# A trunk of feed-forward, gated convolution and RWKV layers with norms

A Trainium2 kernel in Tile, and a series of changes to it. Each change is traced through the code, then its result is given.

The kernel holds 256 tokens of width 1024 in `self.x` and runs feed-forward, convolution and RWKV blocks on them, with weights split into high and low float32r parts so that three matmuls form each product. The RWKV block cuts the tokens into four chunks of 64 and handles 256 channels per `q`; `front`, `inverse`, `chain` and `finish` are generators whose steps the strings in `score` and `end` interleave with weight loads and filler matmuls. The state passes from chunk to chunk in `hvu` tiles through the PSUM region `ps[re, 3]`. Tile inserts the waits and assigns the slots, while `keep_in_program_order` fixes the order of loads and chosen matmuls, and `manual_schedule` fixes the order of ScalarE and VectorE work in the scored part.

## The inputs

The reference program's inputs, by name, type and shape:

~~~text
x: float32 [1, 256, 1024]
norm_g: float32 [2, 3, 1024]
final_g: float32 [1024]
ffn_w_gu: float32 [2, 2, 1024, 5632]
ffn_w_d: float32 [2, 2, 2816, 1024]
conv_w_in: float32 [1, 1024, 3072]
conv_w: float32 [1, 3, 1024]
conv_w_out: float32 [1, 1024, 1024]
rwkv_mu: float32 [1, 6, 1024]
rwkv_w_rkv: float32 [1, 3, 1024, 1024]
rwkv_w0: float32 [1, 1024]
rwkv_w1: float32 [1, 1024, 64]
rwkv_w2: float32 [1, 64, 1024]
rwkv_a0: float32 [1, 1024]
rwkv_a1: float32 [1, 1024, 64]
rwkv_a2: float32 [1, 64, 1024]
rwkv_g1: float32 [1, 1024, 160]
rwkv_g2: float32 [1, 160, 1024]
rwkv_k_k: float32 [1, 1024]
rwkv_k_a: float32 [1, 1024]
rwkv_r_k: float32 [1, 16, 64]
rwkv_ln_w: float32 [1, 1024]
rwkv_ln_b: float32 [1, 1024]
rwkv_w_o: float32 [1, 1024, 1024]
rwkv_v0: float32 [0, 1024]
rwkv_v1: float32 [0, 1024, 32]
rwkv_v2: float32 [0, 32, 1024]
~~~

## The kernel

This version passes the check below. Parts that the changes do not touch are left out, as marked.

~~~python
from collections import deque
from contextlib import ExitStack, contextmanager, nullcontext
from types import SimpleNamespace
import concourse.bass as bass
import concourse.tile as tile
from concourse import mybir
from concourse._compat import with_exitstack
from concourse.masks import make_identity
F32 = mybir.dt.float32
F32R = mybir.dt.float32r
AF = mybir.ActivationFunctionType
ALU = mybir.AluOpType
AX = mybir.AxisListType
T = 256
D = 1024
F = 2816
H = 16
KT = D // 128
FT = F // 128
KAPPA = 0.6065306597126334
class Trunk:
    def __init__(self, ctx, tc, bufs):
        self.tc, self.nc = tc, tc.nc
        nc = tc.nc
        self.const = ctx.enter_context(tc.tile_pool(name="const", bufs=1))
        self.rwp = ctx.enter_context(tc.tile_pool(name="rwp", bufs=1))
        self.front = ctx.enter_context(tc.tile_pool(name="front", bufs=1))
        self.dram = ctx.enter_context(tc.tile_pool(name="dram", bufs=1, space=bass.MemoryType.DRAM))
        self.parts, self.to_part, self.to_split, self.to_store = {}, deque(), deque(), deque()
        self.trp = ctx.enter_context(tc.tile_pool(name="trp", bufs=2, space=bass.MemoryType.PSUM))
        self.turn = False
        self.raw_bufs, self.hi_bufs, self.lo_bufs = bufs
        self.fixed = self.const.tile([128, 1298], F32, name="fixed")
# ... lines 34 to 36 left out
        self.x = self.const.tile([128, 2, D], F32, name="x")
        self.nhalf = self.fixed_cols(8)
        nc.gpsimd.memset(self.nhalf, -0.5)
    def load(self, dst, src):
        return self.tc.keep_in_program_order(self.nc.sync.dma_start(dst, src))
    def mm(self, out, lhsT, rhs):
        self.tc.keep_in_program_order(self.nc.tensor.matmul(out, lhsT, rhs, start=True, stop=True))
    def tp(self, out, in_):
        self.tc.keep_in_program_order(self.nc.tensor.transpose(out=out, in_=in_, identity=self.ident))
    def fixed_cols(self, n):
        c0 = self.fixed_used
        self.fixed_used += n
        return self.fixed[:, c0:c0 + n]
    @contextmanager
    def wide_weights(self):
        with self.tc.tile_pool(name="wp", bufs=1, reuse_waits="tile") as self.wp:
            yield
    @contextmanager
    def banks(self, **bufs):
        with self.tc.tile_pool(name="ps", bufs=1, space=bass.MemoryType.PSUM, reuse_waits="tile") as ps:
            self.ps, self.bank_bufs = ps, bufs
            self.mm_tags = deque(bufs)
            yield
    def bank(self, tag, name=None):
        if tag in ("pair0", "pair1"):
            return self.pair[:, int(tag[-1])]
        return self.ps.tile([128, 512], F32, tag=tag, name=name or tag, bufs=self.bank_bufs[tag])
    def mm_bank(self, name):
        self.mm_tags.rotate(-1)
        return self.bank(self.mm_tags[-1], name)
    def tr_bank(self, name):
        return self.trp.tile([128, 512], F32, tag="tr", name=name, bufs=2)
    def weights(self, src, shape, name, between=()):
        nc = self.nc
        raw = self.wp.tile(shape, F32, tag="raw", name="raw_" + name, bufs=self.raw_bufs)
        hi = self.wp.tile(shape, F32R, tag="whi", name="hi_" + name, bufs=self.hi_bufs)
        lo = self.wp.tile(shape, F32R, tag="wlo", name="lo_" + name, bufs=self.lo_bufs)
        n = shape[1] // (len(between) + 1)
        for i in range(len(between) + 1):
            ks = slice(i * n, i * n + n)
            if isinstance(src, tuple):
                self.load(raw[:, ks, 0], src[0][:, ks])
                self.load(raw[:, ks, 1], src[1][:, ks])
            else:
                self.load(raw[:, ks], src[:, ks])
            if i < len(between):
                between[i]()
            nc.scalar.copy(hi[:, ks], raw[:, ks])
            nc.vector.tensor_tensor(lo[:, ks], raw[:, ks], hi[:, ks].bitcast(F32), ALU.subtract)
        return hi, lo
    def product(self, out, xh, xl, wh, wl, start, stop, keep=lambda z: z):
        mm = self.nc.tensor.matmul
        keep(mm(out, xh, wh, start=start, stop=False))
        keep(mm(out, xh, wl, start=False, stop=False))
        keep(mm(out, xl, wh, start=False, stop=stop))
    def split(self, hi, lo, src, keep=lambda z: z):
        keep(self.nc.scalar.copy(hi, src))
        keep(self.nc.vector.tensor_tensor(lo, src, hi.bitcast(F32), ALU.subtract))
    def wide(self, shape, name, tag="xg", bufs=3):
        return self.front.tile(shape, F32, name=name, tag=tag, bufs=bufs)
    def bcast_row(self, row, name):
        g = self.wide([128, D], name, "g", 1)
        for h in range(2):
            hs = slice(h * 512, h * 512 + 512)
            self.load(g[:, hs], row[hs].partition_broadcast(128))
        return g
    def halves(self, t):
        nc, pool = self.nc, self.front
        junk = self.wide([128, D], "junk")
        ss = pool.tile([128, 3], F32, name="ss", tag="ss", bufs=2)
        used = []
        def half(h, c0=0, n=512):
            hs = slice(h * 512 + c0, h * 512 + c0 + n)
            i = len(used)
            used.append(nc.scalar.activation(junk[:, hs], self.x[:, t, hs], AF.Square, accum_out=ss[:, i:i + 1]))
        def rstd():
            ms = pool.tile([128, 2], F32, name="ms", tag="ms", bufs=2)
            if len(used) == 3:
                nc.vector.tensor_tensor(ss[:, 0:1], ss[:, 0:1], ss[:, 1:2], ALU.add)
            n = len(used) - 1
            nc.vector.tensor_scalar(ms[:, 0:1], ss[:, 0:1], 1.0 / D, 1e-5, op0=ALU.mult, op1=ALU.add)
            nc.vector.scalar_tensor_tensor(ms[:, 1:2], ss[:, n:n + 1], 1.0 / D, ms[:, 0:1], ALU.mult, ALU.add)
            rs = pool.tile([128, 1], F32, name="rs", tag="rs", bufs=4)
            self.last_rs = nc.gpsimd.tensor_tensor(rs, ms[:, 1:2], self.nhalf[:, 0:1], ALU.pow)
            return rs
        return half, rstd
    def norm_T(self, g, first=None):
        nc = self.nc
        xh = self.front.tile([128, KT, T], F32R, name="xh")
        xl = self.front.tile([128, KT, T], F32R, name="xl")
# ... lines 127 to 149 left out
    def norm_out(self, g_row, out):
# ... lines 151 to 153 left out
        def step(t, h, c0=0, n=512):
            if h == 0:
                now["sq"] = *self.halves(t), self.wide([128, D], "y")
            half, rstd, y = now["sq"]
            half(h, c0, n)
            hs = slice(h * 512 + c0, h * 512 + c0 + n)
            nc.vector.tensor_tensor(y[:, hs], self.x[:, t, hs], g[:, hs], ALU.mult)
            if h * 512 + c0 + n == D:
                rs = rstd()
                nc.vector.tensor_scalar(y[:, 0:512], y[:, 0:512], rs, None, op0=ALU.mult)
                nc.scalar.activation(y[:, 512:D], y[:, 512:D], AF.Copy, scale=rs)
                for i in range(2):
                    hs = slice(i * 512, i * 512 + 512)
                    nc.sync.dma_start(out[0, t * 128:t * 128 + 128, hs], y[:, hs])
        return step, None
    def norm_rows(self):
        nc = self.nc
        now, xn = {}, {}
        after = SimpleNamespace(first=None, late=deque())
        after.ready = [self.narrow(("k", 0, i), "k") for i in range(3)]
        def turn(t):
            out = []
            for h in range(2):
                out.append(self.tr_bank("hT"))
                for j in range(4):
                    nc.tensor.transpose(out=out[h][:, j * 128:(j + 1) * 128],
                                        in_=xn[t][:, h * 512 + j * 128:h * 512 + (j + 1) * 128], identity=self.ident)
            return out
        def step(t, h, c0=0, n=512):
            if h == 0:
                now["sq"] = self.halves(t)
            half, rstd = now["sq"]
            half(h)
            if h == 1:
                rs = rstd()
                xn[t] = self.wide([128, D], "xn")
                for i in range(2):
                    hs = slice(i * 512, i * 512 + 512)
                    nc.vector.tensor_scalar(xn[t][:, hs], self.x[:, t, hs], rs, None, op0=ALU.mult)
            if t == 1 and h == 0:
                after.banks = turn(0)
        after.turn = turn
        return step, after
    def project_out(self, ah, al, kt, w_out, alpha, groups, step, out, beside=True, kc=2):
        nc = self.nc
        acc = [[self.mm_bank(f"acc{t}{h}") for h in range(2)] for t in range(2)]
        k0, posts = 0, deque()
        keep = lambda z: z
        for n in groups:
            if beside:
                self.part_some(1)
            ws = [self.weights(w_out[(k0 + kc * i) * 128:(k0 + kc * i + kc) * 128, :].rearrange("(k p) n -> p k n", p=128),
                               [128, kc, D], "o") for i in range(n)]
            last = k0 + kc * n == kt
            if last:
                keep = self.tc.keep_in_program_order
                if out is not None and out.first:
                    out.ready.append(out.first())
            for t in range(2):
                for h in range(2):
                    fine = out is None and t == h == 1
                    ts, size = slice(t * 128, t * 128 + 128), 256 if fine and last else 512
                    for c in range(0, 512, size):
                        hs = slice(h * 512 + c, h * 512 + c + size)
                        ps = (self.mm_bank(f"acc{c}") if fine and last else acc[t][h])[:, 0:size]
                        for k in range(k0, k0 + kc * n):
                            (wh, wl), j = ws[(k - k0) // kc], (k - k0) % kc
                            self.product(ps, ah[:, k, ts], al[:, k, ts], wh[:, j, hs], wl[:, j, hs],
                                         k == (k0 if fine and last else 0),
                                         k == kt - 1 or fine and k == kt - kc * groups[-1] - 1, keep)
                        if last or fine and k0 + kc * n == kt - kc * groups[-1]:
                            xs = self.x[:, t, hs]
                            nc.vector.scalar_tensor_tensor(xs, ps, alpha, xs, ALU.mult, ALU.add)
                        if last:
                            posts.append(step(t, h, c, size))
                    if last:
                        for _ in range(t + (t > h)):
                            post = posts.popleft()
                            if post:
                                post()
            k0 += kc * n
        if out is not None and posts[-1]:
            out.late.extend((lambda: None, posts.pop()))
    def ffn_weights(self, w_gu, c=0, kh=0, between=()):
        between = between or (lambda: None,) * (c == 0 and kh == 1)
        wv = w_gu.rearrange("(k p) f -> p k f", p=128)
        return self.weights(tuple(wv[:, 4 * kh:4 * kh + 4, u * F + c * 256:u * F + c * 256 + 256] for u in range(2)),
                            [128, 4, 2, 256], "gu", between)
    def conv_weights(self, w_in, c=0, kh=0):
        between = (lambda: None,) * (c == 0 and kh == 1)
        wv = w_in.rearrange("(k p) f -> p k f", p=128)[:, 4 * kh:4 * kh + 4]
        if c < 4:
            return self.weights(tuple(wv[:, :, u * D + c * 256:u * D + c * 256 + 256] for u in (1, 2)),
                                [128, 4, 2, 256], "ci", between)
        return self.weights(wv[:, :, c * 512 - 4 * 512:c * 512 - 3 * 512], [128, 4, 512], "ci")
    def inner_part(self, normed, ps, ws, t, ks, keep):
        wh, wl = (z.rearrange("p k u f -> p k (u f)") if len(z.shape) == 4 else z for z in ws)
        ts = slice(t * 128, t * 128 + 128)
        for k in ks:
            self.product(ps, normed.xh[:, k, ts], normed.xl[:, k, ts], wh[:, k % 4], wl[:, k % 4],
                         k == 0, k == KT - 1, keep)
    def inner(self, normed, name, weights, c):
        ps = [self.mm_bank(f"{name}{t}") for t in range(2)]
        keep = self.tc.keep_in_program_order if c == 0 else lambda z: z
        for kh in range(2):
            ws = normed.ready.popleft() if normed.ready else weights(c, kh)
            for t in range(2):
                for k in range(4 * kh, 4 * kh + 4, 2):
                    self.inner_part(normed, ps[t], ws, t, range(k, k + 2), keep)
                    if normed.late:
# ... lines 264 to 267 left out
    def ffn(self, normed, w_gu, w_d, follow, beside=True, first=0):
        nc, tc = self.nc, self.tc
        with tc.tile_pool(name="ffn", bufs=1, side="right", reuse_waits="tile") as pool, \
                (nullcontext() if normed.ps else self.banks(mm=6)):
            rstd = normed.rstd
            ah = pool.tile([128, FT, T], F32R, name="ah")
            al = pool.tile([128, FT, T], F32R, name="al")
            if normed.ps:
                normed.ready.extend(self.ffn_weights(w_gu, 1, kh) for kh in range(2))
            for c in range(FT // 2):
# ... lines 278 to 282 left out
                for t in range(2):
                    s = pool.tile([128, 256], F32, name="s", tag="s", bufs=2)
# ... lines 285 to 287 left out
                    a = pool.tile([128, 256], F32, name="a", tag="a", bufs=2)
# ... lines 289 to 296 left out
    def conv(self, normed, w_in, cw, w_out, follow):
        nc, tc = self.nc, self.tc
        with tc.tile_pool(name="conv", bufs=1, reuse_waits="tile") as pool, self.banks(mm=6):
            rstd = normed.rstd
            uh = pool.tile([128, KT, T], F32R, name="uh")
            ul = pool.tile([128, KT, T], F32R, name="ul")
            cT = pool.tile([128, KT, T], F32, name="cT")
            project = lambda c: self.inner(normed, "ci", lambda c, kh: self.conv_weights(w_in, c, kh), c)
            for c in range(4):
# ... lines 306 to 308 left out
                for t in range(2):
                    s = pool.tile([128, 256], F32, name="s", tag="s", bufs=2)
                    nc.scalar.activation(s, ps[t][:, 0:256], AF.Copy, scale=rstd[t])
                    z = pool.tile([128, 256], F32, name="z", tag="z", bufs=2)
# ... lines 313 to 323 left out
            for c in range(2):
                self.part_some(1)
                ps = project(4 + c)
                b = pool.tile([128, 2, 512], F32, name="b", tag="b", bufs=2)
                for t in range(2):
                    nc.scalar.activation(b[:, t], ps[t], AF.Copy, scale=rstd[t])
                for i in range(2):
# ... lines 331 to 337 left out
                    u = pool.tile([128, 2, T], F32, name="u", tag="u", bufs=2)
# ... lines 339 to 356 left out
    def wkv_constants(self):
        nc = self.nc
        sel = nc.gpsimd.affine_select
        def tri(op):
            m = self.fixed_cols(64)
            nc.gpsimd.memset(m, 1.0)
            for e in range(2):
                r = slice(64 * e, 64 * e + 64)
                sel(out=m[r], in_=m[r], pattern=[[1, 64]], base=0, channel_multiplier=-1, compare_op=op, fill=0.0)
            return m
        self.masks = self.fixed[:, self.fixed_used:self.fixed_used + 128]
        self.strict = tri(ALU.is_gt)
        self.incl = tri(ALU.is_ge)
        self.eye = self.fixed_cols(64)
        nc.gpsimd.tensor_tensor(self.eye, self.incl, self.strict, ALU.subtract)
        self.lev = {}
        for l in (1, 2, 4, 8, 16):
            self.lev[l] = m = self.fixed_cols(64)
            nc.gpsimd.memset(m, 0.0)
            for e in range(2):
                r = slice(64 * e, 64 * e + 64)
                me = m[r]
                v = me.rearrange("p (b h r) -> p b h r", h=2, r=l)[:, :, 0]
                nc.gpsimd.memset(v, 1.0)
                nb = 32 // l
                sel(out=v, in_=v, pattern=[[-2 * l, nb], [0, l]], base=-l, channel_multiplier=1,
                    compare_op=ALU.is_ge, fill=0.0)
                sel(out=v, in_=v, pattern=[[2 * l, nb], [0, l]], base=2 * l - 1, channel_multiplier=-1,
                    compare_op=ALU.is_ge, fill=0.0)
                sel(out=me, in_=me, pattern=[[-1, 64]], base=0, channel_multiplier=1,
                    compare_op=ALU.not_equal, fill=1.0)
        self.cum = self.fixed_cols(128)
        nc.gpsimd.memset(self.cum, 0.0)
        for e in range(2):
            r = slice(64 * e, 64 * e + 64)
            nc.gpsimd.tensor_copy(self.cum[r, r], self.incl[r])
        pt = self.tr_bank("count")
        ones = self.fixed_cols(8)
        nc.gpsimd.memset(ones, 1.0)
        nc.tensor.matmul(pt[:, 0:8], self.cum, ones, start=True, stop=True)
        self.decay = self.fixed_cols(8)
        for i, (m, a) in enumerate(((-KAPPA / 2, 0.0), (KAPPA / 2, 0.0), (-KAPPA / 2, KAPPA / 2))):
            nc.vector.tensor_scalar(self.decay[:, i:i + 1], pt[:, i:i + 1], m, a, op0=ALU.mult, op1=ALU.add)
    def wkv_static(self, pool):
        nc = self.nc
        self.xfix, self.p32 = [], []
        for i in range(2):
            xfix = pool.tile([128, 4, 2, 64], F32, name=f"xfix{i}")
            p32 = pool.tile([128, 4, 64], F32, name=f"p32{i}")
            for z in (xfix[:, :, 0], xfix[:, :, 1], p32):
                nc.gpsimd.tensor_copy(z, self.eye.unsqueeze(1).broadcast_to([128, 4, 64]))
            self.xfix.append(xfix)
            self.p32.append(p32)
    @staticmethod
    def tokens(z, c, e):
        return z[64 * c:64 * c + 64].rearrange("p (q e j) -> p q e j", e=2, j=64)[:, :, e]
    def wkv_inverse(self, pool, u, par, duo):
# ... lines 414 to 418 left out
        def ready(l):
            old = by2(x1[:, :, 1]) if l == 1 else src[:, :, :, 1]
            xr = pool.tile([128, 4, 2, 64], F32, name=f"xr{par}", bufs=1) if l > 1 else x1
            def rest():
                if l > 1:
                    n = 2 if l < 32 else 1
                    nc.scalar.copy(xr.rearrange("p (c q) i m -> p c q i m", c=2)[:, :, :, 0:n], src[:, :, :, 0:n])
            if l < 32:
                pb = pool.tile([128, 4, 64], F32, name=f"pb{par}", bufs=1)
                nc.vector.transpose(by2(pb), old)
                rest()
                nc.vector.tensor_tensor(pb, pb, all4(self.lev[l]), ALU.mult)
            else:
                pb = p32
                for e in range(2):
                    lo, hi = slice(64 * e, 64 * e + 32), slice(64 * e + 32, 64 * e + 64)
                    nc.vector.transpose(by2(pb)[hi, :, :, 0:32], old[lo, :, :, 32:64])
                rest()
            return pb, xr
        pb, xr = ready(1)
        yield
        for l in (1, 2, 4, 8, 16, 32):
            n = 2 if l < 32 else 1
            for q in range(2):
                for c in range(2):
                    for e in range(2):
                        to = e ^ (c if 1 < l < 32 else 0)
                        re, out = slice(64 * e, 64 * e + 64), slice(64 * to, 64 * to + 64)
                        i = 2 * c + q
                        self.mm(src[out, c, q, 0:n], pb[re, i], xr[re, i, 0:n])
            yield
            if l < 32:
                pb, xr = ready(2 * l)
            else:
                u["tt"] = pool.tile([128, 2, 2, 64], F32, name="tt", bufs=2)
                nc.scalar.copy(u["tt"], src[:, :, :, 0])
            yield
    def wkv_chunk(self, pool, u, c, first, nxt, y):
        nc = self.nc
        ar, bkt, br, tt, hvu, pc = u["ar"], u["bkt"], u["br"], u["tt"], u["hvu"][c], u["pc"][:, :, c]
        if first:
            for e in range(2):
                nc.gpsimd.memset(hvu[64 * e:64 * e + 64, :, e], 0.0)
        ps = self.bank("ch").rearrange("p (i q m) -> p i q m", i=4, q=2)
        both = [(p, e, slice(64 * e, 64 * e + 64), slice(64 - 64 * e, 128 - 64 * e)) for p in range(2) for e in range(2)]
        halves = both[0:2]
        for p, e, re, ro in both:
            self.mm(ps[re, 0, p], ar[:, c, p, e, 0], hvu[:, p, e])
        for p, e, re, ro in both:
            self.mm(ps[ro, 2, p], ar[:, c, p, e, 1], hvu[:, p, e])
        yield
        rc = pool.tile([128, 2, 64], F32, name="rc", bufs=1)
        nc.scalar.copy(rc, ps[:, 0])
        yield
        for p, e, re, ro in both:
            self.mm(ps[re, 1, p], tt[re, c, p], rc[re, p])
        keeps = nxt is not None and not first
        for _, e, re, ro in halves if keeps else ():
            self.tc.keep_in_program_order(nc.tensor.matmul(ps[re, 3], self.eye[re], hvu[re, :, e], start=True, stop=False))
        yield
        for _, e, re, ro in halves:
            (nc.vector.tensor_copy, nc.scalar.copy)[e](hvu[re, :, e], ps[re, 1])
        for _, e, re, ro in halves:
            nc.scalar.copy(self.tokens(y, c, e), ps[ro, 2])
        yield
        if nxt is not None:
            for p, e, re, ro in both:
                self.tc.keep_in_program_order(nc.tensor.matmul(ps[re, 3, p], bkt[:, c, p, e], hvu[:, p, e],
                                                               start=not keeps, stop=not keeps or p == 1))
        for p, e, re, ro in both:
            self.mm(ps[ro, 0, p], br[re, c, p], hvu[re, p, e])
        yield
        if nxt is not None:
            for _, e, re, ro in halves:
                nc.vector.tensor_tensor(nxt[re, :, e], ps[re, 3], pc[re].unsqueeze(2).broadcast_to([64, 2, 64]), ALU.mult)
        for _, e, re, ro in halves:
            yv = self.tokens(y, c, e)
            nc.vector.tensor_tensor(yv, ps[ro, 0], yv, ALU.add)
        yield
    def part_later(self, key, src):
        self.to_part.append((key, src))
    def part_some(self, n):
        nc = self.nc
        while self.to_store:
            key, hl = self.to_store.popleft()
            self.parts[key] = self.dram.tile([128, 2, 512], F32, name="parts_%d" % len(self.parts))
            self.load(self.parts[key], hl)
        while self.to_split:
            key, hl = self.to_split.popleft()
            hi, lo = hl[:, 0].bitcast(F32R), hl[:, 1]
            nc.scalar.copy(hi, lo)
            nc.vector.tensor_tensor(lo.bitcast(F32R), lo, hi.bitcast(F32), ALU.subtract)
            self.to_store.append((key, hl))
        for _ in range(min(n, len(self.to_part))):
            key, src = self.to_part.popleft()
            hl = self.part_tile("hl_p")
            raw = hl[:, 1]
            self.load(raw.rearrange("p (k n) -> p k n", k=2) if len(src.shape) == 3 else raw, src)
            self.to_split.append((key, hl))
    def part_tile(self, name):
        return self.rwp.tile([128, 2, 512], F32, tag="hl", name=name, bufs=8)
    def narrow(self, key, name):
        hl = self.part_tile("hl_" + name)
        self.load(hl, self.parts[key])
        return hl[:, 0].bitcast(F32R), hl[:, 1].bitcast(F32R)
# ... lines 524 to 541 left out
    def rwkv(self, normed, g, mu, wa1, prm, follow, w_gu, ctx):
# ... lines 543 to 545 left out
        with tc.tile_pool(name="rwkv", bufs=1, side="right", reuse_waits="tile") as cp:
            xs = {n: [cp.tile([128, KT, T], F32R, name=f"x{n}{p}") for p in "hl"] for n in "rv"}
            xs["k"] = [self.front.tile([128, KT, T], F32R, name="x" + p) for p in "hl"]
            gT = cp.tile([128, 2, T], F32, name="gT")
            g2 = self.wide([128, D], "g2a", "g", 1), cp.tile([128, 256], F32, name="g2b")
            rows = {}
            def row_tile(q, *names):
                tl = self.wide([128, len(names), 256], "rows")
                for i, n in enumerate(names):
                    self.load(tl[:, i], prm[n][q * 256:q * 256 + 256].partition_broadcast(128))
                    rows[q, n] = tl[:, i]
            def row_loads():
                row_tile(0, "k_k", "k_a", "r_k")
                row_tile(0, "ln_w", "ln_b")
                self.load(g2[0], prm["g2"][0:128])
                for j in range(4):
                    self.load(g2[1][32 * j:32 * j + 32], prm["g2"][128:160, 256 * j:256 * j + 256])
            lora = []
            for n in "wa":
                lT = cp.tile([65, T], F32, name=n + "T")
                o = cp.tile([65, D], F32, name=n + "2")
                lora.append((lT, o))
            krv = {}
            def project(q, n, bank, keep=lambda z: z):
                xh, xl = xs[n]
                at = {}
                def run(k0, ws):
# ... lines 573 to 582 left out
                    if k0 == KT - 2:
                        krv[q, n] = cp.tile([128, 2, 256], F32, name="p" + n, bufs=3 if n == "v" else 2)
# ... lines 585 to 588 left out
            with tc.tile_pool(name="rwkvA", bufs=1, reuse_waits="tile") as pool, self.banks(mm=6):
                P = [p for q in (1, 2, 3) for n in "krv" for p in project(q, n, "pj", self.tc.keep_in_program_order)]
                loaded = {}
                def ahead():
                    for i in range(4):
                        loaded[i] = [self.narrow(P[i][0][0], "n")]
# ... lines 595 to 598 left out
            def first_weights():
                for kh in range(2):
                    parts = [cp.tile([128, 4, 2, 256], F32, name=f"w{kh}{p}", tag=f"x{'rv'[kh]}{p}") for p in "hl"]
                    first.append([z.bitcast(F32R) for z in parts])
                    for k in (0, 2):
                        for u in range(2):
                            yield ("gu", 4 * kh + k, u), [z[:, k:k + 2, u] for z in parts]
            ctx.enter_context(self.banks(ch=1, fin=1, pj=2))
            self.pair = self.ps.tile([128, 2, 512], F32, name="pair", bufs=1)
            with tc.tile_pool(name="rwkvB", bufs=1, reuse_waits="tile") as pool:
# ... lines 609 to 611 left out
    def rwkv_inputs(self, pool, normed, g, mu, wa1, prm, xs, lora, gT, project, row_loads, ahead):
        nc = self.nc
        hT = pool.tile([128, KT, T + 1], F32, name="hT")
# ... lines 615 to 620 left out
        xx = pool.tile([128, KT, T], F32, name="xx")
        def here(t, banks):
            for h, pt in enumerate(banks):
                for j in range(4):
                    k, out = 4 * h + j, slice(1 + t * 128, 129 + t * 128)
                    if h + t < 2:
                        nc.scalar.activation(hT[:, k, out], pt[:, j * 128:j * 128 + 128], AF.Copy, scale=g[:, k:k + 1])
                    else:
                        nc.vector.tensor_scalar(hT[:, k, out], pt[:, j * 128:j * 128 + 128], g[:, k:k + 1], None,
                                                op0=ALU.mult)
        def less(t):
            ts = slice(t * 128, t * 128 + 128)
            nc.vector.tensor_tensor(xx[:, :, ts], hT[:, :, ts], h0[:, :, ts], ALU.subtract)
        def adapt(t, ks):
            for k in ks:
                for i, w in enumerate(wa1[k // 4]):
                    t0 = t * 128 + 1 - i
                    keep(nc.tensor.matmul(wa[:, t * 128:t * 128 + 128], w[:, k % 4], hT[:, k, t0:t0 + 128],
                                          start=i + k == 0, stop=i == 1 and k == KT - 1))
        def mix(i, k0, n):
            m = pool.tile([128, n, T], F32, name="xs", bufs=3)
            for k in range(k0, k0 + n):
                nc.vector.scalar_tensor_tensor(m[:, k - k0], xx[:, k], mu[:, i, k:k + 1], h0[:, k],
                                               ALU.mult, ALU.add)
            return m
        wg = pool.tile([128, KT, 256], F32, name="l5")
        pg = [self.mm_bank("l") for _ in range(2)]
        def gate_weights():
            self.load(wg[:, :, 0:160], prm["g1"].rearrange("(k p) n -> p k n", p=128))
            for j in range(1, 4):
                nc.gpsimd.tensor_copy(wg[:, :, 128 + 32 * j:160 + 32 * j], wg[:, :, 128:160])
        def gate():
            for k0 in range(0, KT, 2):
                m = mix(5, k0, 2)
                for j in range(2):
                    for i, z in enumerate(pg):
                        keep(nc.tensor.matmul(z[:, 0:T], wg[:, k0 + j, i * 128:i * 128 + 128], m[:, j], start=k0 + j == 0,
                                              stop=k0 + j == KT - 1))
# ... lines 659 to 664 left out
        def weights(m):
            if m < len(steps):
                ws.append([self.narrow(z, steps[m][1]) for z in steps[m][2]])
# ... lines 668 to 702 left out
    def rwkv_heads(self, pool, prm, krv, lora, gT, g2, rows, row_tile, P, loaded, follow,
                   first_weights, first):
        nc = self.nc
        tt, stt = nc.vector.tensor_tensor, nc.vector.scalar_tensor_tensor
        hd = lambda z: z.rearrange("p (h j) -> p h j", j=64)
        bc = lambda z: z.unsqueeze(2).broadcast_to([128, 4, 64])
        T2 = lambda name, b=1: pool.tile([128, 256], F32, name=name, bufs=b)
        s4 = lambda name, b=2: pool.tile([128, 4], F32, name=name, bufs=b)
        us, o = [], {}
        keep = self.tc.keep_in_program_order
        def front(n):
            q, t = divmod(n, 2)
            ts, cs = slice(t * 128, t * 128 + 128), slice(q * 256, q * 256 + 256)
            u = dict(bon=s4("bon", 4), hvu=[])
            us.append(u)
            k, r = (krv[q, i][:, t] for i in "kr")
            P, iP, PP, kk, b, am, rt = (T2(i) for i in ("P", "iP", "PP", "kk", "b", "am", "rt"))
            sa = pool.tile([128, 2, 256], F32, name="sa")
            z = self.tr_bank("z").rearrange("p (i n) -> p i n", i=2)
            for i, (lT, w2) in enumerate(lora):
                self.mm(z[:, i], lT[:, ts], w2[:, cs])
            yield
            nc.gpsimd.tensor_tensor(kk, k, rows[q, "k_k"], ALU.mult)
            nc.scalar.activation(sa, z, AF.Tanh, scale=0.5)
            yield
            s, a = sa[:, 0], sa[:, 1]
            nc.scalar.activation(b, kk, AF.Square)
            stt(am, a, 1.0, rows[q, "k_a"], ALU.subtract, ALU.mult)
            stt(am, am, 2.0, k, ALU.add, ALU.mult)
            yield
            cp = self.tr_bank("cum")
            self.mm(cp[:, 0:256], self.cum, s)
            yield
            ss, rn = s4("ss4"), s4("rn4")
            nc.vector.tensor_reduce(ss, hd(b), AX.X, ALU.add)
            nc.vector.tensor_scalar(ss, ss, 1e-24, None, op0=ALU.max)
            nc.gpsimd.tensor_tensor(rn, ss, self.nhalf[:, 0:4], ALU.pow)
            yield
# ... lines 741 to 757 left out
            ar = u["ar"] = pool.tile([128, 2, 2, 2, 2, 64], F32, name="ar", bufs=3)
            bkt = u["bkt"] = pool.tile([128, 2, 2, 2, 64], F32, name="bkt", bufs=3)
            br = u["br"] = pool.tile([128, 2, 2, 64], F32, name="br", bufs=3)
            bk = pool.tile([128, 2, 2, 2, 64], F32, name="bk")
# ... lines 762 to 778 left out
            gb, gk = (z.rearrange("p (c q s t) -> p c q s t", c=2, q=2, s=2)
                      for z in (self.tr_bank("G0"), self.tr_bank("G1")))
            own = [(e, slice(64 * e, 64 * e + 64), slice(64 - 64 * e, 128 - 64 * e)) for e in range(2)]
            for c in range(2):
                for p in range(2):
                    for e, re, ro in own:
                        self.mm(gb[re, c, p], bk[re, c, p, 0], ar[re, c, p, e])
                    for e, re, ro in own:
                        self.mm(gk[ro, c, p], bk[re, c, p, 1], ar[re, c, p, e])
            yield
            nc.vector.copy_predicated(x0, by4(self.strict).bitcast(mybir.dt.uint32), f(gb[:, :, :, 0]))
# ... lines 790 to 792 left out
            nc.vector.tensor_tensor(f(br), f(gb[:, :, :, 1]), by4(self.incl), ALU.mult)
            yield
            for e, re, ro in own:
                nc.vector.tensor_tensor(ar[ro, :, :, e].rearrange("p c q s t -> p (c q) (s t)"),
                                        gk[ro].rearrange("p c q s t -> p (c q) (s t)"), by4(self.masks[ro], 128), ALU.mult)
                for c in range(2):
                    nc.scalar.copy(bkt[re, c, :, e], self.tokens(b, c, e))
                    nc.scalar.copy(bkt[ro, c, :, e], self.tokens(iP, c, e))
                yield
            cp = self.tr_bank("PT")[:, 0:256]
            for p in range(2):
                self.tp(cp[:, p * 128:p * 128 + 128], P[:, p * 128:p * 128 + 128])
            u["pc"] = s4("pc", 3).rearrange("p (q c) -> p q c", q=2)
            nc.scalar.copy(u["pc"], cp.rearrange("p (q c s) -> p q c s", q=2, c=2)[:, :, :, 63])
            nc.vector.tensor_reduce(u["bon"], hd(am), AX.X, ALU.add)
            nc.vector.tensor_scalar(u["bon"], u["bon"], 0.5, None, op0=ALU.mult)
            yield
        def inverse(n):
            q, t = divmod(n, 2)
            for i, _ in enumerate(self.wkv_inverse(pool, us[n], n % 2, self.pair[:, :, 0:256])):
                if i in (6, 8):
                    c = i // 2 - 3
                    h = pool.tile([128, 2, 2, 64], F32, name="hvu", bufs=6)
                    for e in range(2):
                        nc.scalar.copy(h[64 - 64 * e:128 - 64 * e, :, e], self.tokens(krv[q, "v"][:, t], c, e))
                    us[n]["hvu"].append(h)
                yield
        def chain(n):
            u = us[n]
            u["y"] = T2("y", 2)
            for c in range(2):
                nxt = u["hvu"][1] if c == 0 else us[n + 1]["hvu"][0] if n % 2 == 0 else None
                yield from self.wkv_chunk(pool, u, c, n % 2 == 0 and c == 0, nxt, u["y"])
        def finish(n):
            q, t = divmod(n, 2)
            ts, cs = slice(t * 128, t * 128 + 128), slice(q * 256, q * 256 + 256)
            u, v, y = us[n], krv[q, "v"][:, t], us[n]["y"]
            s1, s2, rn = s4("s1"), s4("s2"), s4("rn4b")
            bv = T2("bv")
            nc.vector.tensor_reduce(s1, hd(y), AX.X, ALU.add)
            stt(hd(y), bc(s1), -1.0 / 64, hd(y), ALU.mult, ALU.add)
            yield
            nc.scalar.activation(bv, y, AF.Square)
            yield
            nc.vector.tensor_reduce(s2, hd(bv), AX.X, ALU.add)
            nc.vector.tensor_scalar(s2, s2, 1.0 / 64, 64e-5, op0=ALU.mult, op1=ALU.add)
            nc.gpsimd.tensor_tensor(rn, s2, self.nhalf[:, 0:4], ALU.pow)
            nc.gpsimd.tensor_tensor(hd(bv), hd(v), bc(u["bon"]), ALU.mult)
            nc.gpsimd.tensor_tensor(bv, bv, rows[q, "ln_b"], ALU.add)
            yield
            gp = self.bank("fin", "g")[:, 0:256]
            qs = slice(32 * q, 32 * q + 32)
            keep(nc.tensor.matmul(gp, gT[:, 0, ts], g2[0][:, cs], start=True, stop=False))
            keep(nc.tensor.matmul(gp, gT[qs, 1, ts], g2[1][qs], start=False, stop=True))
            yield
            tt(hd(y), hd(y), bc(rn), ALU.mult)
            tt(y, y, rows[q, "ln_w"], ALU.mult)
            yield
            tt(y, y, bv, ALU.add)
            tt(y, y, gp, ALU.mult)
            yield
            if t == 0:
                o[q] = [pool.tile([128, 2, T], F32R, name="o" + p, bufs=3) for p in "hl"]
            pt = self.bank("fin", "oT").rearrange("p (k t) -> p k t", k=4)[:, 0:2]
            for j in range(2):
                self.tp(pt[:, j], y[:, j * 128:(j + 1) * 128])
            yield
            self.split(o[q][0][:, :, ts], o[q][1][:, :, ts], pt)
            yield
        def out_steps(q, order, banks=("pj",), step=None):
            ws = {}
            def run(t, h, new):
# ... lines 865 to 880 left out
        O = [out_steps(q, by_h) for q in range(3)]
# ... lines 882 to 888 left out
        def feed():
            if done[0] >= len(P):
                for j, z in enumerate(first_weights):
                    sources.insert(2 * j, (None, *z))
            while sources and (done[1] < 8 or sources[0][2]):
                i, key, to = sources.popleft()
                if to:
                    for j in range(2):
                        self.load(to[j], self.parts[key][:, j].rearrange("p (k n) -> p k n", k=2))
                else:
                    loaded.setdefault(i, []).append(self.narrow(key, "n"))
                    done[1] += 1
        def filler():
            if now:
                src, run = now.pop()
                next(run)
                done[0] += 1
                done[1] -= (2, 1, 0)[len(src)]
            else:
                src, run = todo.popleft()
                run = run(loaded.pop(done[0], []))
                next(run)
                now.append((src, run))
        now = []
        score = (
            'FFF',
            '***LFFFFF****FLFFFF***FLF****LFFF***FLFF****FL',
            'I*FFILFFFII**FFLFII**FFILIFF*LkFIIF**FFLIIFFF**L',
            'I*FCFIFL*CFFICCIL*F*FICFFICFICLCFILCIFFICFF*FLIICCFFF**L',
            'I*FCFIFL**CNFFICNCINL**F*FICFFICFNICLNCFINLkCIFFINCFF**NFLIICCFFF**L',
            'I*FCFIFL*CNFFICNCINL**F*FICFFICFNICLNCFINLCIFFINCFF*NFLIICCFFF**Lw',
            'I*FCFIFL**CNFFICNCINL**F*FICFFICFNICLNCFINLkCIFFINCFF**NFLIICCFFF**L',
            'IFCFIFL*CNFFICNCINL*FFICFFICFNICLNCFINLCIFFINCFF*NFLIICCFFF*Lw',
            'I**FCFIFCLNFFICNICN**FLFF**ICICNFIFCFLCNINF**LCIFICFF**NFNLIICC**L',
            'ICI*CLICNNICN**LICICNILCCNINL*CIICN*NLIICC*Lw',
            'CCL*CNNC*NLC*C*LNCCN*NLCC*NNL*CC*L',
        )
        fronts = (step for n in range(8) for step in front(n))
        feed()
        for _ in score[0]:
            next(fronts)
        with self.tc.manual_schedule(engines={mybir.EngineType.Activation, mybir.EngineType.DVE}):
            for n, order in zip(range(-2, 8), score[1:]):
                steps = dict(F=fronts, C=chain(n) if n >= 0 else None, N=finish(n - 1) if n >= 1 else None,
                             I=us[n + 1]["inv"] if -1 <= n < 7 else None)
                for i in order:
# ... lines 935 to 940 left out
                    elif i == "w":
                        row_tile(n // 2, "ln_w", "ln_b")
                    else:
                        next(steps[i])
        after.ps = [self.bank(tag, f"gu{t}") for t, tag in enumerate(("pair0", "pair1"))]
        def inner(t, k):
            self.inner_part(after, after.ps[t], first[k // 2], t, range(2 * k, 2 * k + 2), keep)
        post = lambda: posts.popleft()()
        last = finish(7)
        end = 'NN*N**LLL**L*L*L*LLL**PNLNP01NNN2ooooP3P4567'
        for i in end:
            if i == "N":
                next(last)
            elif i == "P":
                post()
            elif i == "*":
                if len(todo) > 2 or now:
                    filler()
            elif i == "o":
                filler()
            elif i == "L":
                feed()
            else:
                inner(*divmod(int(i), 4))
        self.mm_tags = deque(("ch", "fin", "pj", "pj", "pair0", "pair1"))
        return after
@with_exitstack
# ... lines 968 to 970 left out
    def before(emit, then):
        emit()
        return then()
    fw = lambda i, j: lambda: k.ffn_weights(ffn_w_gu[i, j])
    def load_x(t, h):
        hs = slice(h * 512, h * 512 + 512)
        k.load(k.x[:, t, hs], x[0, t * 128:t * 128 + 128, hs])
# ... lines 978 to 1013 left out
_INS = ['x', 'norm_g', 'final_g', 'ffn_w_gu', 'ffn_w_d', 'conv_w_in', 'conv_w', 'conv_w_out', 'rwkv_mu', 'rwkv_w_rkv',
        'rwkv_w0', 'rwkv_w1', 'rwkv_w2', 'rwkv_a0', 'rwkv_a1', 'rwkv_a2', 'rwkv_g1', 'rwkv_g2', 'rwkv_k_k', 'rwkv_k_a',
        'rwkv_r_k', 'rwkv_ln_w', 'rwkv_ln_b', 'rwkv_w_o']
def kernel(**inputs):
# ... lines 1018 to 1022 left out
    for name in _INS:
        a = np.ascontiguousarray(inputs[name])
        arrays[f"in_{name}_dram"] = a
        args.append(nc.dram_tensor(f"in_{name}_dram", a.shape, mybir.dt.from_np(a.dtype), kind="ExternalInput").ap())
    args.append(nc.dram_tensor("out_0_dram", (1, T, D), F32, kind="ExternalOutput").ap())
# ... lines 1028 to 1032 left out
~~~

## The check

Each version is built for the chip and then run in the instruction-level simulator with its race detector on. The run must end, and the outputs must be finite and agree with the reference within bounds. A version can fail by a data race (a PSUM bank conflict among them), a semaphore race, a deadlock, NaN or inf, wrong values, a read of memory that it has not written, or a refusal by the build. The simulator fills memory that was never written with NaN and refuses most reads of bytes that still belong to an earlier tile. Tile gives a tile its slot at its first write; tiles of one tag take their slots in the order in which the code first writes them, while other ready work may be reordered; a deadlock over slots is found when the kernel is built.

## Change 1, to the kernel above

~~~diff
--- before.py
+++ after.py
@@ -469,12 +469,13 @@
         yield
         rc = pool.tile([128, 2, 64], F32, name="rc", bufs=1)
         nc.scalar.copy(rc, ps[:, 0])
+        if nxt is not None and not first:
+            hp = pool.tile([128, 2, 64], F32, name="hp", bufs=1)
+            for _, e, re, ro in halves:
+                nc.gpsimd.tensor_tensor(hp[re], hvu[re, :, e], pc[re].unsqueeze(2).broadcast_to([64, 2, 64]), ALU.mult)
         yield
         for p, e, re, ro in both:
             self.mm(ps[re, 1, p], tt[re, c, p], rc[re, p])
-        keeps = nxt is not None and not first
-        for _, e, re, ro in halves if keeps else ():
-            self.tc.keep_in_program_order(nc.tensor.matmul(ps[re, 3], self.eye[re], hvu[re, :, e], start=True, stop=False))
         yield
         for _, e, re, ro in halves:
             (nc.vector.tensor_copy, nc.scalar.copy)[e](hvu[re, :, e], ps[re, 1])
@@ -483,8 +484,7 @@
         yield
         if nxt is not None:
             for p, e, re, ro in both:
-                self.tc.keep_in_program_order(nc.tensor.matmul(ps[re, 3, p], bkt[:, c, p, e], hvu[:, p, e],
-                                                               start=not keeps, stop=not keeps or p == 1))
+                self.mm(ps[re, 3, p], bkt[:, c, p, e], hvu[:, p, e])
         for p, e, re, ro in both:
             self.mm(ps[ro, 0, p], br[re, c, p], hvu[re, p, e])
         yield
~~~

The change removes the identity matmul that put `hvu[re, :, e]` into `ps[re, 3]`, makes the `bkt` matmul a single complete group, and has GpSimd write `hvu` times `pc` into a new tile `hp`. Two things are to be checked: whether the value written to `nxt` still includes the earlier state scaled by `pc`, and whether `hp` reads `hvu[re, :, e]` before `ps[re, 1]` is copied over it.

In the kernel, `self.eye[re]` times `hvu[re, :, e]` starts `ps[re, 3]`, and the `bkt` products add to it through `start=not keeps`. The change leaves `self.mm(ps[re, 3, p], bkt[:, c, p, e], hvu[:, p, e])`, which overwrites, and by that step `hvu[re, :, e]` holds `ps[re, 1]` instead of the state. The line that writes `nxt` is untouched: it multiplies `ps[re, 3]` by `pc` and takes no `hp` operand. So `nxt` receives the chunk's own update without the carried state.

The GpSimd instruction that fills `hp` is written two steps before the copies into `hvu[re, :, e]`, and Tile orders a later write behind an earlier read of the same bytes. `hp` therefore holds the right product, but nothing in `wkv_chunk` reads it.

Each `q` has four chunks of 64 tokens, and the dropped term belongs to the second and third, 8 of 16 calls. The state entering the third chunk lacks what was carried from the first, and that entering the fourth lacks what was carried from the first two, so tokens 128 to 255 come out wrong.

Verdict: it gives wrong values.

Result: the version gave wrong values.

~~~text
output 0 (1, 256, 1024): relative error 1.906e-01 (under 2e-2 is asked for); farthest at (0, 197, 317): 25.483070373535156 for -11.190446853637695
~~~

## Change 2, to the kernel above

~~~diff
--- before.py
+++ after.py
@@ -203,7 +203,7 @@
             if beside:
                 self.part_some(1)
             ws = [self.weights(w_out[(k0 + kc * i) * 128:(k0 + kc * i + kc) * 128, :].rearrange("(k p) n -> p k n", p=128),
-                               [128, kc, D], "o") for i in range(n)]
+                               [128, kc, D], "o", (lambda: None,) * (out is None and k0 + kc * n == kt)) for i in range(n)]
             last = k0 + kc * n == kt
             if last:
                 keep = self.tc.keep_in_program_order
@@ -235,12 +235,12 @@
         if out is not None and posts[-1]:
             out.late.extend((lambda: None, posts.pop()))
     def ffn_weights(self, w_gu, c=0, kh=0, between=()):
-        between = between or (lambda: None,) * (c == 0 and kh == 1)
+        between = between or (lambda: None,) * (c + kh == 1)
         wv = w_gu.rearrange("(k p) f -> p k f", p=128)
         return self.weights(tuple(wv[:, 4 * kh:4 * kh + 4, u * F + c * 256:u * F + c * 256 + 256] for u in range(2)),
                             [128, 4, 2, 256], "gu", between)
     def conv_weights(self, w_in, c=0, kh=0):
-        between = (lambda: None,) * (c == 0 and kh == 1)
+        between = (lambda: None,) * (c + kh == 1)
         wv = w_in.rearrange("(k p) f -> p k f", p=128)[:, 4 * kh:4 * kh + 4]
         if c < 4:
             return self.weights(tuple(wv[:, :, u * D + c * 256:u * D + c * 256 + 256] for u in (1, 2)),
@@ -442,8 +442,7 @@
             for q in range(2):
                 for c in range(2):
                     for e in range(2):
-                        to = e ^ (c if 1 < l < 32 else 0)
-                        re, out = slice(64 * e, 64 * e + 64), slice(64 * to, 64 * to + 64)
+                        re, out = slice(64 * e, 64 * e + 64), slice(64 * (e ^ c), 64 * (e ^ c) + 64)
                         i = 2 * c + q
                         self.mm(src[out, c, q, 0:n], pb[re, i], xr[re, i, 0:n])
             yield
@@ -477,7 +476,7 @@
             self.tc.keep_in_program_order(nc.tensor.matmul(ps[re, 3], self.eye[re], hvu[re, :, e], start=True, stop=False))
         yield
         for _, e, re, ro in halves:
-            (nc.vector.tensor_copy, nc.scalar.copy)[e](hvu[re, :, e], ps[re, 1])
+            nc.scalar.copy(hvu[re, :, e], ps[re, 1])
         for _, e, re, ro in halves:
             nc.scalar.copy(self.tokens(y, c, e), ps[ro, 2])
         yield
@@ -716,7 +715,8 @@
             u = dict(bon=s4("bon", 4), hvu=[])
             us.append(u)
             k, r = (krv[q, i][:, t] for i in "kr")
-            P, iP, PP, kk, b, am, rt = (T2(i) for i in ("P", "iP", "PP", "kk", "b", "am", "rt"))
+            P, PP, kk, am, rt = (T2(i) for i in ("P", "PP", "kk", "am", "rt"))
+            iP, b = (T2(i, 2) for i in ("iP", "b"))
             sa = pool.tile([128, 2, 256], F32, name="sa")
             z = self.tr_bank("z").rearrange("p (i n) -> p i n", i=2)
             for i, (lT, w2) in enumerate(lora):
@@ -796,10 +796,10 @@
                 nc.vector.tensor_tensor(ar[ro, :, :, e].rearrange("p c q s t -> p (c q) (s t)"),
                                         gk[ro].rearrange("p c q s t -> p (c q) (s t)"), by4(self.masks[ro], 128), ALU.mult)
                 for c in range(2):
-                    nc.scalar.copy(bkt[re, c, :, e], self.tokens(b, c, e))
-                    nc.scalar.copy(bkt[ro, c, :, e], self.tokens(iP, c, e))
+                    self.load(bkt[re, c, :, e], self.tokens(b, c, e))
+                    self.load(bkt[ro, c, :, e], self.tokens(iP, c, e))
                 yield
-            cp = self.tr_bank("PT")[:, 0:256]
+            cp = self.bank("fin", "PT")[:, 0:256]
             for p in range(2):
                 self.tp(cp[:, p * 128:p * 128 + 128], P[:, p * 128:p * 128 + 128])
             u["pc"] = s4("pc", 3).rearrange("p (q c) -> p q c", q=2)
@@ -814,7 +814,7 @@
                     c = i // 2 - 3
                     h = pool.tile([128, 2, 2, 64], F32, name="hvu", bufs=6)
                     for e in range(2):
-                        nc.scalar.copy(h[64 - 64 * e:128 - 64 * e, :, e], self.tokens(krv[q, "v"][:, t], c, e))
+                        self.load(h[64 - 64 * e:128 - 64 * e, :, e], self.tokens(krv[q, "v"][:, t], c, e))
                     us[n]["hvu"].append(h)
                 yield
         def chain(n):
@@ -912,16 +912,16 @@
         now = []
         score = (
             'FFF',
-            '***LFFFFF****FLFFFF***FLF****LFFF***FLFF****FL',
-            'I*FFILFFFII**FFLFII**FFILIFF*LkFIIF**FFLIIFFF**L',
-            'I*FCFIFL*CFFICCIL*F*FICFFICFICLCFILCIFFICFF*FLIICCFFF**L',
-            'I*FCFIFL**CNFFICNCINL**F*FICFFICFNICLNCFINLkCIFFINCFF**NFLIICCFFF**L',
-            'I*FCFIFL*CNFFICNCINL**F*FICFFICFNICLNCFINLCIFFINCFF*NFLIICCFFF**Lw',
-            'I*FCFIFL**CNFFICNCINL**F*FICFFICFNICLNCFINLkCIFFINCFF**NFLIICCFFF**L',
-            'IFCFIFL*CNFFICNCINL*FFICFFICFNICLNCFINLCIFFINCFF*NFLIICCFFF*Lw',
-            'I**FCFIFCLNFFICNICN**FLFF**ICICNFIFCFLCNINF**LCIFICFF**NFNLIICC**L',
-            'ICI*CLICNNICN**LICICNILCCNINL*CIICN*NLIICC*Lw',
-            'CCL*CNNC*NLC*C*LNCCN*NLCC*NNL*CC*L',
+            '**F*FFFL***FFLFF*FF***FL**F*FLFF****LFF*FF*L*',
+            'FIFIF*F*IFL**IFF*FL*IILF*FIILFF*kFIIF**FLFIIFFLF*',
+            'I*FCFIFL*CFICLF*I*CFFICFFIL*CFICICFILCFI*CFFF*FLIILCCF*',
+            'FFFI*FFCLC*NFI*FCNCILIN*F*FICFFICFNICLNCFINLkCIFINCFF*F**NFLIICCFFF*L',
+            'FI*CLFIFFCNFI*CNCIN**LF*FICFFIFCNICLNCILNFCIFINFCFF**NFLIICCFFF*Lw',
+            '*IFCFI*CNFLNFFICCIN*L**FFICFFICICLFNCNLINFkCIFFINC*FF*F*NLICICFFFL',
+            '*IFFIC*LCFIFNCNC*INF*L*FFICFFICFILFNCNCNLCIIFIFCNFFF*ICCLNLwI',
+            'FFF*I*FCFIFC*LNFICNIF*CN**FLFFICICNFIFCFLNINCI*LCFFICFLF**NI*ICN*CL',
+            'FICI*CNNIC*LLICN*I*CICNILCCNINL*CIINCN*L*IICCLw',
+            'CNCL*NCC*NL*CC*LNNCNC*LCC*NNL*CC*L',
         )
         fronts = (step for n in range(8) for step in front(n))
         feed()
@@ -947,7 +947,7 @@
             self.inner_part(after, after.ps[t], first[k // 2], t, range(2 * k, 2 * k + 2), keep)
         post = lambda: posts.popleft()()
         last = finish(7)
-        end = 'NN*N**LLL**L*L*L*LLL**PNLNP01NNN2ooooP3P4567'
+        end = 'NN*N**LLL***L*L*LLLL*N*PLNPN01NN2ooooP3P4567'
         for i in end:
             if i == "N":
                 next(last)
~~~

The change rewrites `score` and `end`, moves the `bkt` and `hvu` copies to `self.load`, puts `PT` in `fin`, double-buffers `iP` and `b`, applies `e ^ c` at every level, and splits more weight loads. Two things are to be checked: whether each `fin` tile can be released before the next of `PT`, `g` and `oT` needs it, and whether the program-ordered loads never wait on work behind them.

`self.banks(ch=1, fin=1, pj=2)` gives `fin` one slot. `finish` has eight steps: `g` is written at the fourth and last read at the sixth, `oT` is written at the seventh and read by `self.split` at the eighth. The 152 `F`s make 19 steps per front, and `PT` is the nineteenth. Before the row for `n = 3` stand 3+19+19+17+21+19 = 98 `F`s, so its sixteenth `F` emits front 5's `PT`. That row contains `INC*FF*F*NL`: seventh `N`, sixteenth `F`, eighth `N`.

Under `manual_schedule`, ScalarE keeps written order, so the copy into `u["pc"]`, which reads `PT`, precedes the copy in `split`. `PT` waits for `oT`'s slot, `oT` is held until `split` runs, `split` stands behind the `u["pc"]` copy, and that copy waits for `PT`.

The loads stall with it: program-ordered products behind `PT` keep the eight `hl` slots, so the next `self.narrow` gets none. Front 6's `Square` of `kk` is behind the same copy, so front 7's `kk` finds its only slot held.

Verdict: it deadlocks.

Result: the version deadlocked.

~~~text
DeadlockException: Deadlock detected!
Tile kk_7819 (needed by I-7828, InstTensorTensor from kernel.py::725) is waiting for a slot of tag 'kk' (without tag= or offset=, a tile's tag is its name) of pool 'rwkvB' (bufs=1); all of that tag's slots are held by kk_7506.
Tile hl_n_7485 (needed by I-7486, InstDMACopy from kernel.py::41) is waiting for a slot of tag 'hl' of pool 'rwp' (bufs=8); all of that tag's slots are held by hl_n_6865, hl_n_6966, hl_n_6968, hl_n_7142, hl_n_7191, hl_n_7250, hl_n_7371, hl_n_7483.
Tile PT_7466 (needed by I-7467, InstMatmult from kernel.py::45) is waiting for a slot of tag 'fin' of pool 'ps' (bufs=1); all of that tag's slots are held by oT_7437.
If the tiles on a line above must be live at the same time, raise bufs= for their tag or give some of them another tag.
[cut]
~~~

## Change 3, to the kernel above

~~~diff
--- before.py
+++ after.py
@@ -203,7 +203,7 @@
             if beside:
                 self.part_some(1)
             ws = [self.weights(w_out[(k0 + kc * i) * 128:(k0 + kc * i + kc) * 128, :].rearrange("(k p) n -> p k n", p=128),
-                               [128, kc, D], "o") for i in range(n)]
+                               [128, kc, D], "o", (lambda: None,) * (out is None and k0 + kc * n == kt)) for i in range(n)]
             last = k0 + kc * n == kt
             if last:
                 keep = self.tc.keep_in_program_order
~~~

The change passes one empty `between` callback to `weights` for the last group of `project_out` when `out is None`, so that those weights are loaded and split in two pieces along `shape[1]`. Two things are to be checked: whether `kc` is even at every such call so that the two slices cover `raw`, `hi` and `lo`, and whether the matmuls reading `wh[:, j]` and `wl[:, j]` wait for their piece.

`project_out` is declared with `kc=2` as its default, and with that value these tiles are `[128, 2, 1024]`, 8192 bytes per partition, the size that `[128, 4, 2, 256]` also takes. One callback gives `n = shape[1] // (len(between) + 1)` = 2 // 2 = 1, and the two passes use slices 0:1 and 1:2. Each pass loads `raw[:, ks]` from `src[:, ks]`, copies it to `hi[:, ks]` and subtracts into `lo[:, ks]`, so both columns of all three tiles are written with the same values as by one pass.

The matmuls take `wh[:, j, hs]` and `wl[:, j, hs]` with `j = (k - k0) % kc`, which is 0 or 1. The list `ws` is complete before the first of them is written, so Tile has seen the copy and the subtraction of either column and makes the reader wait for them.

Each call still takes one `raw`, one `whi` and one `wlo` tile, first written in that order. The second load goes into a slot already held, so it adds no wait for a slot.

Verdict: it passes the check.

Result: the version passed the check.
